# A change to a kernel

A Trainium2 kernel in raw Bass. Each change is traced through the code before it is run; then its result is given, and at the end why.

## The inputs

From the reference program:

~~~python
D_MODEL = 1024
BATCH = 1
SEQ = 512
DEPTH = 2
N_EVEN = (DEPTH + 1) // 2
N_ODD = DEPTH // 2
MLA_HEADS = 8
MLA_Q_RANK = 384
MLA_KV_RANK = 256
MLA_NOPE = 64
MLA_ROPE = 32
MLA_V = 64
MLA_QK = MLA_NOPE + MLA_ROPE
Q_BLOCK = 128
RET_HEADS = 8
RET_DK = 64
RET_DV = 64
RET_CHUNK = 128
RET_DECAY_BASE = 5.0
GLA_HEADS = 4
GLA_DK = 128
GLA_DV = 256
GLA_GATE_RANK = 16
GLA_TAU = 16.0
GLA_CHUNK = 64
D_FF = 2816
CONV_W = 3
ROPE_THETA = 10000.0
EPS = 1e-6
EVEN_SPLIT = (MLA_Q_RANK, MLA_KV_RANK, MLA_ROPE,
              RET_HEADS * RET_DK, RET_HEADS * RET_DK, RET_HEADS * RET_DV, RET_HEADS * RET_DV)
EVEN_IN = MLA_Q_RANK + MLA_KV_RANK + MLA_ROPE + 2 * RET_HEADS * RET_DK + 2 * RET_HEADS * RET_DV
EVEN_OUT = MLA_HEADS * MLA_V + RET_HEADS * RET_DV
ODD_SPLIT = (GLA_HEADS * GLA_DK, GLA_HEADS * GLA_DK, GLA_HEADS * GLA_DV, GLA_HEADS * GLA_DV,
             GLA_GATE_RANK, GLA_GATE_RANK)
ODD_OUT = GLA_HEADS * GLA_DV
D_MIX = D_MODEL
FOX_HEADS = 8
N_GROUPS = 4
def setup_inputs(seed=0):
    out = dict(first_inputs(seed))
    for name, value in second_inputs(seed + 1).items():
        if name != "x":
            out[name + "_2"] = value
    return out
def setup_inputs(seed=0):
    import zlib
    import numpy as np
    out = dict(_drawn_inputs(seed))
    spreads = {}
    factors = {'mla_q_norm': 8.0,
     'mla_kv_norm': 8.0,
     'mla_q_head_norm': 8.0,
     'mla_k_head_norm': 8.0,
     'ret_out_norm': 13.175,
     'gla_b_gate_fwd': 2.996,
     'gla_b_gate_bwd': 3.142,
     'gla_out_norm': 12.255,
     'ffn_conv_b': 2.75,
     's5_a_re_2': 64.0,
     's5_a_im_2': 31.928,
     's5_log_dt_2': 36.304,
     's5_b_re_2': 45.888,
     's5_b_im_2': 49.872,
     's5_c_re_2': 48.296,
     's5_c_im_2': 51.496,
     's5_b_glu_2': 200.0,
     'mlstm_conv_b_2': 48.455,
     'mlstm_i_bias_2': 64.0,
     'moe_b_group_2': 27.109,
     'moe_b_expert_2': 27.149,
     'ffn_norm': 4.205}
    for name, (base, spread) in spreads.items():
        noise = np.random.default_rng([zlib.crc32(name.encode()), seed]).standard_normal(out[name].shape)
        drawn = base * np.exp(spread * noise) if base else spread * noise
        out[name] = jnp.asarray(drawn.astype(out[name].dtype))
    for name, factor in factors.items():
        out[name] = (out[name] * factor).astype(out[name].dtype)
    return out
~~~

## The kernel

This version passes the check below. Parts that the changes do not touch are left out, as marked.

~~~python
from contextlib import ExitStack
import numpy as np
import concourse.bass as bass
from concourse import mybir
ALU = mybir.AluOpType
ACT = mybir.ActivationFunctionType
F32 = mybir.dt.float32
F16 = mybir.dt.float16
U32 = mybir.dt.uint32
I32 = mybir.dt.int32
AX = mybir.AxisListType.X
MUL, ADD, SUB, MAX, MIN = ALU.mult, ALU.add, ALU.subtract, ALU.max, ALU.min
S = 512
D = 1024
KT = 8
FF = 22
# ... lines 17 to 24 left out
ALPHA = 4.0 ** 0.25
# ... lines 26 to 69 left out
    def up(self, *event):
        self.n += 1
        self.at[event] = self.n
        return self.sem, 1
    def dma(self, *event):
        self.n += 16
        self.at[event] = self.n
        return self.sem, 16
    def mark(self, *event):
        self.at[event] = self.n
    def past(self, *event):
        return self.sem, self.at[event]
    def now(self):
        return self.sem, self.n
class Count(Sig):
    def past(self, *event):
        return self.sem, 0
# ... lines 87 to 94 left out
    def wait_ge(self, sem, value):
        if self.seen.get(id(sem), 0) < value:
            self.seen[id(sem)] = value
            self.e.wait_ge(sem, value)
# ... lines 99 to 106 left out
class Kernel:
    def __init__(self, nc, ins, out, ctx):
        self.nc, self.ins, self.out, self.ctx = nc, ins, out, ctx
        self.sems, self.sigs, self.kind = {}, {}, Count
        self.X = self.sb("X", [128, KT, S])
        self.T = self.sb("T", [128, NT, S])
        self.AS = self.sb("AS", [128, 2 * KT, S], F16)
        self.raw = self.sb("raw", [128, 2, SLOT])
        self.WS = self.sb("WS", [128, 2, 2, SLOT], F16)
        self.junk = self.sb("junk", [128, 1024], F16)
        self.cols = self.sb("cols", [128, NCOL])
        self.csts = self.sb("csts", [128, NCST])
# ... lines 119 to 125 stand in the diff
        self.wide8 = self.wide.rearrange("p (t s) -> p t s", t=8)
        self.as_hi = [self.AS[:, i, :] for i in range(KT)]
        self.as_lo = [self.AS[:, KT + i, :] for i in range(KT)]
        self.rows_d = [nc.dram_tensor(f"moe_x{i}", (S, D), F32, kind="Internal").ap() for i in range(2)]
        self.gate_d = nc.dram_tensor("mlstm_gates", (16, S), F32, kind="Internal").ap()
        self.out_d = [nc.dram_tensor(f"moe_y{i}", (16 * 128, D), F32, kind="Internal").ap() for i in range(2)]
    def sb(self, name, shape, dt=F32):
        return self.ctx.enter_context(self.nc.sbuf_tensor(name, shape, dt))
    def s(self, name):
        if name not in self.sigs:
            if name not in self.sems:
                self.sems[name] = self.ctx.enter_context(self.nc.semaphore(name))
            self.sigs[name] = self.kind(self.sems[name])
        return self.sigs[name]
# ... lines 140 to 146 left out
    def col(self, name, i=0, p0=0, p1=128, n=1):
        a = COL[name][0] + i
        return self.cols[p0:p1, a:a + n]
    def cst(self, name, p=128, a=0, n=None):
        c, w = CST[name]
        n = w if n is None else n
        return self.csts[0:p, c + a:c + a + n]
# ... lines 154 to 165 left out
    def weights(self, i):
# ... lines 167 to 205 left out
    e.tensor_scalar(ti, ti, -0.5, 130 + 63.5 + log2n / 2, MUL, ADD).then_inc(*sig.up("half", *event))
# ... lines 207 to 326 left out
def pe_warm(k, e, out, n):
    for _ in range(n):
        e.matmul(out, k.cst("ones"), k.cst("ones"), start=True, stop=True, skip_group_check=True)
# ... lines 330 to 335 left out
    e.activation(out, src, ACT.Ln, scale=1.0 / n, bias=eps).then_inc(*sig.up("ln", *event))
    w.wait_ge(*sig.now())
    e.activation(out, out, ACT.Exp, scale=-0.5).then_inc(*sig.up(*event))
def act_root(e, x, n, eps, sig, *event):
    e.activation(x, x, ACT.Sqrt, scale=1.0 / n, bias=eps).then_inc(*sig.up("root", *event))
# ... lines 341 to 374 left out
    e.tensor_reduce(sm[:, 288:289], sm[:, 256:256 + n], AX, ADD).then_inc(*v.up("sum", tag))
# ... lines 376 to 461 left out
    e.activation(t1, t1, ACT.Exp, scale=-1.0).then_inc(*sig.up("exp", *event))
    w.wait_ge(*sig.now())
    e.activation(t1, t1, ACT.Ln, bias=1.0).then_inc(*sig.up(*event))
# ... lines 465 to 545 left out
def even0_pe(k, e, w):
    m, p, a, v, g = even0_tiles(k), k.s("pe_even0"), k.s("act_even0"), k.s("dve_even0"), k.s("pool_even0")
    PB = k.PB
# ... lines 549 to 642 left out
    def turned(what, j):
# ... lines 644 to 739 left out
def even0_act(k, e, w):
    m, p, a, v, g = even0_tiles(k), k.s("pe_even0"), k.s("act_even0"), k.s("dve_even0"), k.s("pool_even0")
    PB, H = k.PB, k.h
# ... lines 743 to 745 left out
    def normed(i):
        w.wait_ge(*k.s("dve_setup").past("gain"))
        w.wait_ge(*v.past("h", "norm", i))
        e.activation(k.as_hi[i], m.h0[i], ACT.Identity, scale=k.sc[:, 64:65]).then_inc(*a.up("hi", "norm", i))
# ... lines 750 to 786 left out
        e.activation(cos, cos, ACT.Sin, scale=-1.0, bias=k.col("halfpi")).then_inc(*a.up("cos", what))
# ... lines 788 to 845 left out
    def turned(what, j, g):
# ... lines 847 to 854 left out
    def prob(n, u):
# ... lines 856 to 860 left out
        e.activation(m.prob[u][n % 3], PB[MLA_SCORE[n % 2][u]][:, :], ACT.Exp, scale=-1.0, bias=m.low[u][n % 2],
                     accum_out=m.den[u][n % 2]).then_inc(*a.up("prob", n, u))
# ... lines 863 to 929 left out
        e.scalar_tensor_tensor(sin, tmp, -c, sin, MUL, ADD).then_inc(*v.up("rest", what, i))
    w.wait_ge(*v.now())
    e.tensor_scalar(sin, sin, PI_IN, -PI_IN, MIN, MAX).then_inc(*v.up("angle", what))
def even0_dve(k, e, w):
    m, p, a, v, g = even0_tiles(k), k.s("pe_even0"), k.s("act_even0"), k.s("dve_even0"), k.s("pool_even0")
    PB, H = k.PB, k.h
    act = k.normed_parts("even0", 0)
    def normed(i):
        e.scalar_tensor_tensor(m.h0[i], k.x[i], k.col("mix_even", i), m.tmp[2], MUL, MUL).then_inc(*v.up("h", "norm", i))
# ... lines 939 to 995 left out
    for out, name, scale, rest in ((m.qcol, "qhn", -MLA_SCALE, -MLA_SCALE), (m.kcol, "khn", 1.0, 1.0)):
# ... lines 997 to 999 left out
    e.tensor_copy(m.flat, m.ri).then_inc(*v.up("rel", 0))
    w.wait_ge(*v.now())
    e.tensor_scalar(m.flatn, m.flat, -1.0, 0.0, MUL, MAX).then_inc(*v.up("rel", 1))
    e.tensor_scalar(m.flat, m.flat, 0.0, None, MAX).then_inc(*v.up("rel", 2))
# ... lines 1004 to 1032 left out
    def weigh(s, u):
        h, j = 2 * (s // 4) + u, s % 4
        w.wait_ge(*p.past("ret_score", h, j))
        w.wait_ge(*a.past("table", h))
        if s >= 2:
            w.wait_ge(*p.past("ret_value", 2 * ((s - 2) // 4) + u, (s - 2) % 4))
        e.scalar_tensor_tensor(m.st[2 * (s % 2) + u], PB[2 * (s % 2) + u][:, :], 0.125,
                               m.dtab[h % 4][:, 384 - 128 * j:896 - 128 * j], MUL, MUL).then_inc(*v.up("weigh", h, j))
# ... lines 1041 to 1083 left out
        row, r = heads(m.rows[j]), m.kss[:, 8 * j:8 * j + 8].unsqueeze(2)
# ... lines 1085 to 1089 left out
        row, r = heads(m.rows[j]), m.qss[:, 8 * j:8 * j + 8]
# ... lines 1091 to 1125 left out
        e.tensor_copy(m.probT[1][n % 2], PB[1][:, :]).then_inc(*v.up("turn", n))
# ... lines 1127 to 1174 left out
        stage, before = f"ffn{layer}", ("even0", "odd0")[layer]
        up, down = f"w_up{layer}", f"w_down{layer}"
# ... lines 1177 to 1187 left out
EARLY = 16
# ... lines 1189 to 1195 left out
def s5_pe(k, e, w, t):
# ... lines 1197 to 1209 left out
    if t == S5_KERN:
        w.wait_ge(*v.past("s5_out", 3))
        w.wait_ge(*a.past("s5_turn", 0))
        for c in range(4):
            for z in range(2):
                for q in range(4):
                    st = 32 * (4 * c + q)
                    out = k.PB[4][32 * q:32 * q + 32, 128 * c:128 * c + 128].rearrange("p (j o) -> p j o", j=4)
                    x = e.matmul(out, z5.bb[z][:, st:st + 32], z5.out4[z][:, :, st:st + 32], start=z == 0, stop=z == 1,
                                 skip_group_check=True)
# ... lines 1220 to 1227 left out
        e.activation(z5.cs, z5.cs, ACT.Sin, scale=-1.0, bias=k.col("halfpi")).then_inc(*a.up("s5_cos"))
# ... lines 1229 to 1235 left out
def s5_products(k, e, w, t):
    z5 = s5_at(k)
    a, v, p = k.s("act_ffn1"), k.s("dve_ffn1"), k.s("pe_ffn1")
    def drive(s):
        lr, li = (x.unsqueeze(2).to_broadcast([128, 16, 32]) for x in z5.lam[3 - s])
        d0, d1, b0, b1, spare = (by_pair(x) for x in (*z5.drive, *z5.bb, z5.spare))
# ... lines 1242 to 1254 left out
    def out(j):
        lr, li = (x.unsqueeze(2).to_broadcast([128, 16, 32]) for x in z5.lam[j])
        c0, c1, o0, o1, spare = (by_pair(x) for x in (z5.out[0][0], z5.out[1][0], z5.out[0][j], z5.out[1][j], z5.spare))
# ... lines 1258 to 1268 left out
    if t == S5_B:
        zr, zi = (x.unsqueeze(2).to_broadcast([128, 16, 32]) for x in (z5.zr, z5.zi))
        b0, b1, br, bi, spare = (by_pair(x) for x in (*z5.bb, z5.br, z5.bi, z5.spare))
# ... lines 1272 to 1430 left out
def ffn_act(k, e, w, layer):
# ... lines 1432 to 1451 left out
    for t in range(2 * FF):
# ... lines 1453 to 1457 left out
        if t % 2 == 0:
# ... lines 1459 to 1462 left out
            e.activation(c, k.PB[t % 4][:, :], ACT.Identity, scale=m.tap[(t // 4) % 2][:, 1, i % 2:i % 2 + 1],
                         bias=k.col(f"cb{layer}", i)).then_inc(*a.up("conv", i))
# ... lines 1465 to 1496 left out
def ffn_dve(k, e, w, layer):
# ... lines 1498 to 1506 left out
    def total(g):
        a0, a1 = ((0, EARLY), (EARLY, FF))[g]
# ... lines 1509 to 1511 left out
        e.tensor_reduce(k.small[:, 288:289], k.small[:, 256 + a0:256 + a1], AX, ADD).then_inc(*v.up("sum", "hid", g))
# ... lines 1513 to 1619 left out
    return k.PB[b[0 if q in (1, 2) else 1]][:, 256 * (q // 2):256 * (q // 2) + 256]
# ... lines 1621 to 1641 left out
    PB = k.PB
# ... lines 1643 to 1784 left out
    PB, H = k.PB, k.h
# ... lines 1786 to 1886 left out
    PB, H = k.PB, k.h
# ... lines 1888 to 1957 left out
                    e.tensor_copy(new, ps).then_inc(*v.up("S", h, n, d))
# ... lines 1959 to 1963 left out
                    e.scalar_tensor_tensor(new, old, m.dec[h][d][:, c:c + 1], ps, MUL, ADD).then_inc(*v.up("S", h, n, d))
# ... lines 1965 to 1969 left out
                e.tensor_reduce(k.small[:, 288:289], k.small[:, 256:264], AX, ADD).then_inc(*v.up("sum", "mix"))
# ... lines 1971 to 2028 left out
def pe_layernorm(k, e, w, layer):
# ... lines 2030 to 2039 left out
    for n in range(2):
        for j in range(4):
            x = e.matmul(k.PB[7][32 * j:32 * j + 32, :], m.gwr[:, 4 * n + j, :], k.x[4 * n + j], start=n == 0, stop=n == 1,
                         skip_group_check=True)
# ... lines 2044 to 2071 left out
def dve_layernorm(k, e, w, layer):
# ... lines 2073 to 2075 left out
    e.tensor_reduce(m.fold, k.cst("ident").rearrange("p (j e) -> p e j", j=4), AX, ADD).then_inc(*v.up("fold"))
# ... lines 2077 to 2080 left out
    w.wait_ge(*p.past("shift"))
    e.tensor_tensor(m.bias, k.PB[2][:, 0:20], k.col(f"mb{layer}", n=20), ADD).then_inc(*v.up("shift"))
# ... lines 2083 to 2085 left out
def pool_layernorm(k, e, w, layer, *done):
# ... lines 2087 to 2090 left out
    row = 2 * layer
    e.dma_start(k.T[:, 47, 0:160], k.ins[f"w_route{layer}"]).then_inc(*k.s("in_route").dma(layer))
    e.iota(m.slot.bitcast(I32), [[1, S]], base=0, channel_multiplier=0).then_inc(*g.up("slot_int"))
    w.wait_ge(*g.now())
    e.tensor_copy(m.slot, m.slot.bitcast(I32)).then_inc(*g.up("slot"))
# ... lines 2096 to 2101 left out
    e.memset(m.xT[0][0:64, :], 0.0).then_inc(*g.up("zero"))
# ... lines 2103 to 2108 left out
    e.tensor_scalar(m.tok16, m.tok, -2048.0, None, ADD).then_inc(*g.up("tok16"))
    e.tensor_scalar(m.own, m.num, 64.0, -1.0, MUL, ADD).then_inc(*g.up("own"))
    e.dma_start(k.out_d[layer][64 * NU - 64:64 * NU, :], m.xT[0][0:64, :]).then_inc(*k.s("out_zero").dma(layer))
# ... lines 2112 to 2117 stand in the diff
        vv = [k.t(8 + i) for i in range(4)]
        u = [k.t(i) for i in range(16, 20)]
        cum, c, t2, one = (k.t(i, 0, 8) for i in (20, 26, 27, 41))
# ... lines 2121 to 2125 left out
        low, den, inv = ([k.small[:, a + 4 * i:a + 4 * i + 4] for i in range(2)] for a in (224, 248, 312))
# ... lines 2127 to 2130 left out
        sums, totals, tmp = (k.small[:, a:a + 2] for a in (288, 290, 292))
        hi = [k.t(i).bitcast(F16)[:, 0:S] for i in (36, 37, 39)] + k.as_hi[3:]
        lo = [k.t(i).bitcast(F16)[:, S:2 * S] for i in (36, 37, 39)] + k.as_lo[3:]
# ... lines 2134 to 2137 left out
def s5_at(k):
    class At:
        mag, r, kk, cs, sn, f4, mag4 = (k.small[:, 16 * i:16 * i + 16] for i in range(1, 8))
# ... lines 2141 to 2147 left out
        spare, drive = k.t(0), [k.t(1), k.t(2)]
# ... lines 2149 to 2152 left out
        turn = [(k.t(21), k.t(22)), (k.t(28), k.t(33)), (k.t(12), k.t(13)), (k.t(23), k.t(40))]
# ... lines 2154 to 2198 left out
def even1_pe(k, e, w):
    m, z5 = even1_at(k), s5_at(k)
    p, a, v, g = k.s("pe_even1"), k.s("act_even1"), k.s("dve_even1"), k.s("pool_even1")
    PB = k.PB
# ... lines 2203 to 2272 left out
    def observe(c):
        w.wait_ge(*v.past(*(("y", c - 1) if c else ("s5_x", 1, 3))))
        for j in range(4):
            for q in range(4):
                rows = slice(32 * q, 32 * q + 32)
                o = 128 * c + 32 * j
                e.matmul(PB[7][rows, 128 * j:S], z5.kern[rows, o:o + 32], m.u[c][rows, 0:S - 128 * j], start=j == 0, stop=False,
                         skip_group_check=True)
# ... lines 2281 to 2314 left out
        if bank in FOX_OUT:
            w.wait_ge(*v.past("divide", 6 + FOX_OUT.index(bank)))
        elif bank in FOX_TURN:
# ... lines 2318 to 2338 left out
def even1_act(k, e, w):
    m, z5 = even1_at(k), s5_at(k)
    p, a, v, g = k.s("pe_even1"), k.s("act_even1"), k.s("dve_even1"), k.s("pool_even1")
    PB = k.PB
# ... lines 2343 to 2349 left out
        e.activation(co, co, ACT.Sin, scale=-6.283184, bias=k.col("halfpi")).then_inc(*a.up("cos", q))
        e.activation(si, si, ACT.Sin, scale=6.283184).then_inc(*a.up("sines", q))
# ... lines 2352 to 2395 left out
    def prob(h, i):
# ... lines 2397 to 2402 left out
        e.activation(m.prob[i][:, 0:n], PB[fox_score_bank(h, i)][:, 0:n], ACT.Exp, scale=-1.0,
                     bias=m.low[h % 2][:, i:i + 1], accum_out=m.den[h % 2][:, i:i + 1]).then_inc(*a.up("prob", h, i))
# ... lines 2405 to 2465 left out
def even1_dve(k, e, w):
    m, z5 = even1_at(k), s5_at(k)
    p, a, v, g = k.s("pe_even1"), k.s("act_even1"), k.s("dve_even1"), k.s("pool_even1")
    PB = k.PB
# ... lines 2470 to 2555 left out
        e.tensor_copy(m.probT[i % 2][:, 0:n], PB[FOX_TURN[i % 2]][:, 0:n]).then_inc(*v.up("turn", h, i))
# ... lines 2557 to 2587 left out
    for h in range(8):
# ... lines 2589 to 2608 left out
        if h == 5:
            w.wait_ge(*k.s("act_junk").past("even1", "y", 3))
            e.tensor_reduce(m.sums[:, 0:1], k.small[:, 256:260], AX, ADD).then_inc(*v.up("sum", "y"))
            e.tensor_reduce(m.sums[:, 1:2], k.small[:, 256:264], AX, ADD).then_inc(*v.up("sum", "mix"))
# ... lines 2613 to 2618 left out
def even1_pool(k, e, w):
# ... lines 2620 to 2630 left out
    w.wait_ge(*v.past("sum", "mix"))
    e.partition_all_reduce(m.totals, m.sums, 128, bass.bass_isa.ReduceOp.add).then_inc(*g.up("total", "mix"))
    pool_ahead(k, e, w, "w_out_even_2", range(8))
    pool_layernorm(k, e, w, 0, p.past("back", 3), v.past("lo", "mix", KT - 1))
NE, NU, NB = 16, 32, 16
# ... lines 2636 to 2641 stand in the diff
LAST_OUT = ("w_out_even_2", "w_out_odd_2")
def moe_slots(k, layer):
    i = place(LAST_OUT[layer], 7)[0]
# ... lines 2645 to 2649 left out
def slot(n, u):
    return 2 * (n % 2) + u
def experts(n):
    return (2 * ORDER[n], 2 * ORDER[n] + 1) if ORDER[n] < NE // 2 else None
def sp_moe_up(k, e, w, layer, n, u):
    s, x = slot(n, u), experts(n)[u]
    e.dma_start(moe_slots(k, layer)[0][s], k.ins[f"moe_up{layer}"][128 * x:128 * x + 128, :]).then_inc(
        *k.s(f"in_up{s}").dma(layer, n))
def sp_moe_down(k, e, w, layer, n, u):
    s, x = slot(n, u), experts(n)[u]
# ... lines 2660 to 2673 left out
def moe_at(k, layer):
    class At:
        stage, row = f"moe{layer}", 2 * layer + 1
        gu, dn = moe_slots(k, layer)
        xg = [k.flat(36 + 2 * i, 38 + 2 * i, 1024) for i in range(2)]
        xT = [k.flat(40 + 2 * i, 42 + 2 * i, 1024) for i in range(2)]
        hid, sl, hT = ([k.T[:, t, 256 * i:256 * i + 256] for i in range(2)] for t in (44, 45, 46))
        wr = k.T[:, 47, 0:160].rearrange("p (k e) -> p k e", k=8)
        slot = k.t(48)
        rcol = k.small[:, 156:160]
        ln_rows = [k.X[:, 2 * i:2 * i + 2, :].rearrange("p a b -> p (a b)") for i in range(2)]
        xrow = k.wide.rearrange("p (q d) -> p q d", q=4)
        xflat = k.X[:, :, :].rearrange("p a b -> p (a b)")
        onehot = xflat[:, 0:2048].bitcast(F16).rearrange("p (k s) -> p k s", k=8)
        yst = [k.X[:, 4 + 2 * i:6 + 2 * i, :].rearrange("p a b -> p (a b)") for i in range(2)]
# ... lines 2689 to 2691 left out
        both = k.T[:, 49, 194:258].rearrange("p (q e) -> p q e", q=4)
        more, end, far, one16 = (k.T[:, 49, a:a + 16] for a in (258, 274, 290, 306))
        at, over = (k.T[:, 49, a:a + 64].rearrange("p (q e) -> p q e", q=4) for a in (322, 386))
        pos, rel, w_f = k.T[:, 49, 450:458], k.T[:, 49, 458:466], k.T[:, 49, 466:482]
        fold, gwr = k.T[:, 46, 0:32], k.T[:, 46, 64:320].rearrange("p (k e) -> p k e", k=8)
        bias, parts = k.T[:, 46, 320:340], k.t(44)
        ml, rest, cum64 = (k.T[:, 47, a:a + 64].rearrange("p (q e) -> p q e", q=4) for a in (160, 224, 288))
        before = k.T[:, 46, 384:448].rearrange("p (q e) -> p q e", q=4)
        fresh, cum = k.T[:, 47, 400:416], k.T[:, 47, 416:432]
        own, fresh64 = k.T[:, 47, 432:448], k.T[:, 47, 448:512]
        cmp_ = k.T[:, 45, 0:16 * (NU - NE)].rearrange("p (b e) -> p b e", b=NU - NE)
        lg = k.small[:, 0:80].rearrange("p (a b) -> p a b", a=4)
        top0, group, pen, less = k.small[:, 80:84], *(k.small[:, a:a + 16] for a in (84, 100, 116))
        top1, top2, many, den, w1, w2 = (k.small[:, a:a + 4] for a in (132, 136, 140, 144, 148, 152))
        pos_i, w_i, x_i = (k.small[:, o:o + n].bitcast(U32) for o, n in ((256, 8), (264, NU - NE), (288, NB)))
# ... lines 2707 to 2717 stand in the diff
    m = moe_at(k, layer)
    p, a, v = (k.s(f"{n}_{m.stage}") for n in ("pe", "act", "dve"))
    for q in (0, 2, 1, 3):
        w.wait_ge(*a.past("row", q, 1))
        e.dma_start(k.rows_d[layer][128 * q:128 * q + 128, :], m.xrow[:, q, :]).then_inc(*k.s(f"out_row{q}").dma(layer))
    for n in range(NB):
        if n + 2 < NB and experts(n + 2):
# ... lines 2725 to 2727 left out
        if n == 6:
            w.wait_ge(*p.past("ids", 12))
            for i in range(2):
                e.dma_start(m.ln_rows[i], k.ins["ln_rows"][4 * i + 2 * layer, :].partition_broadcast(128)).then_inc(
                    *k.s(f"in_ln{i}").dma(layer))
        if n > 0:
            sp_moe_out(k, e, w, layer, n - 1)
            if n + 1 < NB and experts(n + 1):
# ... lines 2736 to 2743 stand in the diff
    w.wait_ge(*k.s(f"act_{m.stage}").past("down", b))
    w.wait_ge(*k.s(f"dve_{m.stage}").past("down", b))
    o = 128 * ORDER[b]
    if b == LONE:
        for u in range(2):
            e.dma_start(k.out_d[layer][o:o + 64, 512 * u:512 * u + 512], m.yst[b % 2][64 * u:64 * u + 64, 0:512]).then_inc(
                *k.s(f"out_y{b % 2}").dma(layer, b))
    else:
        e.dma_start(k.out_d[layer][o:o + 128, :], m.yst[b % 2]).then_inc(*k.s(f"out_y{b % 2}").dma(layer, b))
def moe_pe(k, e, w, layer):
    m = moe_at(k, layer)
    p, a, v, g = (k.s(f"{n}_{m.stage}") for n in ("pe", "act", "dve", "pool"))
    PB = k.PB
    def row(q, half):
        if half:
            w.wait_ge(*a.past("row", q, 0))
        pe_moe_row(k, e, w, layer, q, half)
# ... lines 2761 to 2768 left out
    e.matmul(m.upto[:, 16:64], k.cst("ones"), m.before[:, 0:3, :].rearrange("p q e -> p (q e)"), start=False, stop=True,
             skip_group_check=True)
    e.matmul(m.all_, k.cst("ones"), m.before[:, 3, :], start=True, stop=True, skip_group_check=True).then_inc(*p.up("count"))
    row(1, 1)
    row(3, 1)
    def ids(r, b0, b1):
        w.wait_ge(*v.past("match", r, 7, 128 if b1 - b0 == 1 else S))
# ... lines 2776 to 2781 left out
    def turn(b):
        w.wait_ge(*k.s(f"in_x{b % 2}").past(layer, b))
        for half in range(2):
            if b:
                w.wait_ge(*(v if half else a).past("turn", b - 1))
# ... lines 2787 to 2810 left out
    def down_lone():
# ... lines 2812 to 2816 left out
        for c in range(2):
            for u in range(2):
                r, n = slice(64 * u, 64 * u + 64), 1024 * c + 512 * u
                x = e.matmul(PB[5][r, :], m.hT[b % 2][:, 64 * c:64 * c + 64], m.dn[s][:, n:n + 512], start=c == 0, stop=c == 1,
                             skip_group_check=True)
# ... lines 2822 to 2824 left out
    def up(b):
        for u in range(2):
            w.wait_ge(*k.s(f"in_up{slot(b, u)}" if experts(b) else f"in_more_up{slot(b, u)}").past(layer, b))
        w.wait_ge(*a.past("turn", b))
        w.wait_ge(*v.past("turn", b))
        if b >= 2:
            w.wait_ge(*v.past("hid", b - 2))
        for c in range(KT):
            for u in range(2):
                r = slice(64 * u, 64 * u + 64)
                x = e.matmul(PB[2 + b % 2][r, :], m.xT[b % 2][:, 128 * c + 64 * u:128 * c + 64 * u + 64],
                             m.gu[slot(b, u)][:, 512 * c:512 * c + 512], start=c == 0, stop=c == KT - 1,
                             skip_group_check=True)
        x.then_inc(*p.up("up", b))
# ... lines 2839 to 2845 left out
    def down(b):
        w.wait_ge(*v.past("hT", b))
        for u in range(2):
            w.wait_ge(*k.s(f"in_down{slot(b, u)}" if experts(b) else f"in_more_down{slot(b, u)}").past(layer, b))
        for half in range(2):
            if b:
                w.wait_ge(*(v if half else a).past("down", b - 1))
# ... lines 2853 to 2860 left out
            x.then_inc(*p.up("down", b, half))
# ... lines 2862 to 2864 left out
    pe_warm(k, e, PB[0][:, 0:128], 8)
    ids(0, 1, 4)
    pe_warm(k, e, PB[0][:, 0:128], 18)
    turn(0)
    for b in range(NB):
# ... lines 2870 to 2876 left out
        if b + 1 < NB:
# ... lines 2878 to 2881 left out
            down(b - 1)
        if b == LONE:
# ... lines 2884 to 2899 stand in the diff
    PB = k.PB
    w.wait_ge(*k.s(f"pe_{MIXER[layer]}").past("rstd"))
    e.activation(m.rcol, PB[6][:, :].rearrange("p (q c) -> p q c", q=4)[:, :, 0], ACT.Copy).then_inc(*a.up("rcol"))
    w.wait_ge(*a.now())
    for half in range(2):
        for q in (0, 2, 1, 3):
            w.wait_ge(*p.past("row", q, half))
            e.activation(m.xrow[:, q, 512 * half:512 * half + 512], PB[q][:, :], ACT.Identity, scale=m.rcol[:, q:q + 1]).then_inc(
                *a.up("row", q, half))
# ... lines 2909 to 2913 left out
    def turn(b):
# ... lines 2915 to 2917 left out
        else:
            w.wait_ge(*k.s("out_zero").past(layer))
        for i in range(4):
            c = 8 * (m.row - 1) + i
            e.activation(m.xT[b % 2][:, 128 * i:128 * i + 128], PB[0][:, 128 * i:128 * i + 128], ACT.Identity,
                         scale=k.col("lng", c), bias=k.col("lnb", c)).then_inc(*a.up("turn", b))
    def down(b):
        w.wait_ge(*p.past("down", b, 0))
        if b >= 2:
            w.wait_ge(*k.s(f"out_y{b % 2}").past(layer, b - 2))
        e.activation(m.yst[b % 2][:, 0:512], PB[5][:, :], ACT.Copy).then_inc(*a.up("down", b))
# ... lines 2929 to 2933 left out
    def down_lone():
        w.wait_ge(*p.past("down", LONE))
        w.wait_ge(*k.s(f"out_y{LONE % 2}").past(layer, LONE - 2))
        e.activation(m.yst[LONE % 2][0:64, 0:512], PB[5][0:64, :], ACT.Copy).then_inc(*a.up("down", LONE))
    turn(0)
    for b in range(NB):
        silu(b, 128 if b == LONE else 256)
        if b + 1 < NB:
            turn(b + 1)
        if b == LONE + 1:
            down_lone()
        elif b > 0:
# ... lines 2946 to 2959 stand in the diff
        e.activation(m.junk, m.z[q], ACT.Square, bias=m.neg[:, q:q + 1], accum_out=m.var[:, q:q + 1]).then_inc(
# ... lines 2961 to 2975 stand in the diff
            e.activation(k.as_hi[i], k.x[i], ACT.Identity, scale=s).then_inc(*a.up("hi", "x", i))
def moe_dve(k, e, w, layer):
    m = moe_at(k, layer)
    p, a, v, g = (k.s(f"{n}_{m.stage}") for n in ("pe", "act", "dve", "pool"))
    PB = k.PB
    def wide(a, n=4):
        return a.unsqueeze(2).to_broadcast([128, 4, n])
    def first(n, src, mx, eq, cum, fresh):
# ... lines 2984 to 2986 left out
        e.tensor_tensor(eq, src, wide(mx, src.shape[2]), ALU.is_equal).then_inc(*v.up("equal", n))
# ... lines 2988 to 2991 left out
        e.scalar_tensor_tensor(flat, cum, 1.0, flat, ALU.is_equal, MUL).then_inc(*v.up("first", n))
# ... lines 2993 to 2995 left out
    w.wait_ge(*k.s(f"dve_{MIXER[layer]}").past("shift"))
    e.tensor_tensor(m.lg, by4(PB[5][:, 0:80]), m.bias.unsqueeze(1).to_broadcast([128, 4, 20]), ADD).then_inc(*v.up("lg"))
# ... lines 2998 to 3005 left out
    e.scalar_tensor_tensor(m.rest, pairs[0], -FAR, m.ml, MUL, ADD).then_inc(*v.up("rest"))
    first(2, m.rest, m.top2, pairs[1], cum64, m.fresh64)
    w.wait_ge(*v.now())
    e.tensor_tensor(m.both, pairs[0], pairs[1], ADD).then_inc(*v.up("both"))
    w.wait_ge(*v.now())
    e.tensor_tensor(m.before[:, 1, :], m.both[:, 0, :], m.both[:, 1, :], ADD).then_inc(*v.up("before", 1))
    e.tensor_copy(m.before[:, 0, :], m.both[:, 0, :]).then_inc(*v.up("before", 0))
    w.wait_ge(*v.now())
    e.tensor_tensor(m.before[:, 2, :], m.before[:, 1, :], m.both[:, 2, :], ADD).then_inc(*v.up("before", 2))
    w.wait_ge(*v.now())
    e.tensor_tensor(m.before[:, 3, :], m.before[:, 2, :], m.both[:, 3, :], ADD).then_inc(*v.up("before", 3))
# ... lines 3017 to 3056 left out
                e.tensor_scalar(m.rel, m.pos, float(512 * r), None, SUB).then_inc(*v.up("rel", r))
# ... lines 3058 to 3065 left out
    def turn(b):
# ... lines 3067 to 3069 left out
        else:
            w.wait_ge(*k.s("out_zero").past(layer))
        for i in range(4):
            c = 8 * (m.row - 1) + 4 + i
            e.tensor_scalar(m.xT[b % 2][:, 512 + 128 * i:640 + 128 * i], PB[1][:, 128 * i:128 * i + 128], k.col("lng", c),
                            k.col("lnb", c), MUL, ADD).then_inc(*v.up("turn", b))
    def down(b):
        w.wait_ge(*p.past("down", b, 1))
        if b >= 2:
            w.wait_ge(*k.s(f"out_y{b % 2}").past(layer, b - 2))
        e.tensor_copy(m.yst[b % 2][:, 512:1024], PB[6][:, :]).then_inc(*v.up("down", b))
# ... lines 3081 to 3096 left out
    e.scalar_tensor_tensor(m.w1, m.den, 1.0, m.many, ADD, MUL).then_inc(*v.up("weight", 0))
    w.wait_ge(*v.now())
    e.reciprocal(m.w1, m.w1).then_inc(*v.up("weight", 1))
    w.wait_ge(*v.now())
    e.tensor_tensor(m.w2, m.w1, m.den, MUL).then_inc(*v.up("weights"))
# ... lines 3102 to 3107 left out
    def turned(b, n):
        w.wait_ge(*p.past("turn_hid", b))
        if b >= 2:
            w.wait_ge(*p.past("down", b - 2))
        e.tensor_copy(m.hT[b % 2][:, 0:n], PB[4][:, 0:n]).then_inc(*v.up("hT", b))
    def down_lone():
# ... lines 3114 to 3119 stand in the diff
            ids(4 * IDS_AFTER[b], 4 * IDS_AFTER[b] + 4)
        if b + 1 < NB:
            turn(b + 1)
# ... lines 3123 to 3126 left out
        turned(b, 128 if b == LONE else 256)
        if b >= 8:
            q, n = (b - 8) // 2, b % 2
            w.wait_ge(*k.s(f"in_ln{n}").past(layer))
            if n:
# ... lines 3132 to 3138 stand in the diff
            match((b + 1) // 2, 4 * ((b + 1) % 2), 4 * ((b + 1) % 2) + 4)
    down(NB - 1)
    def normed(q):
# ... lines 3142 to 3165 stand in the diff
    for i in range(KT):
        if i in (2, 4):
            x_odd(i + 3)
# ... lines 3169 to 3173 left out
def moe_pool(k, e, w, layer):
    m = moe_at(k, layer)
    p, a, v, g = (k.s(f"{n}_{m.stage}") for n in ("pe", "act", "dve", "pool"))
    def load_x(b):
        if b < NB:
            w.wait_ge(*v.past("ids", ORDER[b]))
# ... lines 3180 to 3183 left out
            at = bass.IndirectOffsetOnAxis(m.x_i[:, ORDER[b]:ORDER[b] + 1], 0)
            e.indirect_dma_start(m.xg[b % 2], None, k.rows_d[layer], at, bounds_check=S - 1, oob_is_err=False).then_inc(
# ... lines 3186 to 3188 left out
    def more(n, u):
        return bass.IndirectOffsetOnAxis(m.w_i[:, 2 * ORDER[n] - NE + u:2 * ORDER[n] - NE + u + 1], 0)
    for b in range(NB):
        load_x(b + 2)
        if b + 2 < NB and not experts(b + 2):
            w.wait_ge(*v.past("w_i"))
            w.wait_ge(*p.past("up", b))
            for u in range(1 if b + 2 == LONE else 2):
                s = slot(b + 2, u)
                e.indirect_dma_start(m.gu[s], None, k.ins[f"moe_up{layer}"], more(b + 2, u), bounds_check=128 * NE - 1,
                                     oob_is_err=False).then_inc(*k.s(f"in_more_up{s}").dma(layer, b + 2))
        if b and b + 1 < NB and not experts(b + 1):
            w.wait_ge(*p.past("down", b - 1))
            for u in range(1 if b + 1 == LONE else 2):
                s = slot(b + 1, u)
# ... lines 3204 to 3212 stand in the diff
            e.indirect_dma_start(m.y[2 * q + i], None, k.out_d[layer], at).then_inc(*k.s(f"in_y{2 * q + i}").dma(layer))
def odd1_at(k):
    class At:
# ... lines 3216 to 3219 left out
        tap = [k.small[:, 32 + 16 * i:48 + 16 * i].rearrange("p (j t) -> p j t", j=4) for i in range(2)]
# ... lines 3221 to 3224 left out
        ac = k.small[:, 0:32].rearrange("p (j h) -> p j h", j=4)
        dd = [k.wide8[:, i, :] for i in range(3)]
        sel = k.wide[0:20, 3 * S:8 * S]
# ... lines 3228 to 3230 left out
        den = [k.T[0:r, 40, 128 * i:128 * i + 128] for i, r in enumerate(rows)]
        floor = [k.T[0:r, 40, 256 + 128 * i:384 + 128 * i] for i, r in enumerate(rows)]
# ... lines 3233 to 3243 left out
def odd1_pe(k, e, w):
    m, p, a, v, g = odd1_at(k), k.s("pe_odd1"), k.s("act_odd1"), k.s("dve_odd1"), k.s("pool_odd1")
    PB = k.PB
# ... lines 3247 to 3281 left out
    def value(n):
# ... lines 3283 to 3290 left out
        e.matmul(b[:, lo:S], m.vv[:, j, 128 * h:128 * h + 128], st[:, lo:S], start=j == 0, stop=j == 3,
                 skip_group_check=True).then_inc(*p.up("value", n))
# ... lines 3293 to 3331 left out
def odd1_act(k, e, w):
    m, p, a, v, g = odd1_at(k), k.s("pe_odd1"), k.s("act_odd1"), k.s("dve_odd1"), k.s("pool_odd1")
    PB, name = k.PB, "w_in_odd_2"
# ... lines 3335 to 3337 left out
    for t in range(16):
# ... lines 3339 to 3341 left out
        e.activation(m.qk[t], PB[t % 4][:, :], ACT.Identity, scale=m.tap[(t // 4) % 2][:, 3, t % 4:t % 4 + 1],
                     bias=k.col("mcb", t)).then_inc(*a.up("conv", t))
# ... lines 3344 to 3357 left out
    e.activation(m.en, m.t1, ACT.Exp, scale=-1.0).then_inc(*a.up("en"))
# ... lines 3359 to 3397 left out
def odd1_dve(k, e, w):
    m, p, a, v, g = odd1_at(k), k.s("pe_odd1"), k.s("act_odd1"), k.s("dve_odd1"), k.s("pool_odd1")
    PB, name = k.PB, "w_in_odd_2"
# ... lines 3401 to 3463 left out
    def add(n):
# ... lines 3465 to 3470 left out
        e.tensor_tensor(m.acc[h % 2][:, lo:S], m.acc[h % 2][:, lo:S], m.st[j - 1][:, lo:S], ADD).then_inc(*v.up("acc", n))
# ... lines 3472 to 3504 left out
    dve_out(k, e, w, "odd1", "w_out_odd_2", k.given_parts("odd1", "mix"), "mean")
    dve_layernorm(k, e, w, 1)
# ... lines 3507 to 3513 stand in the diff
        pool_ahead(k, e, w, name, [t])
    pool_ahead(k, e, w, name, range(16, 20))
# ... lines 3516 to 3525 left out
    for i, (h0, h1) in enumerate(((8, 8 + EARLY_HEADS), (8 + EARLY_HEADS, 16))):
# ... lines 3527 to 3739 left out
        up = a["ffn_w_up"][l]
# ... lines 3741 to 3744 left out
        up = np.concatenate([a["moe_w_gate_2"][l], a["moe_w_up_2"][l]], 2).reshape(16, 8, 128, 512)
        out[f"moe_up{l}"] = np.ascontiguousarray(up.transpose(0, 2, 1, 3)).reshape(16 * 128, 4096)
        down = a["moe_w_down_2"][l].reshape(16, 2, 128, 1024)
# ... lines 3748 to 3782 left out
~~~

## The check

Each version is built for the chip and then run in the instruction-level simulator with its race detector on. The run must end, and the outputs must be finite and agree with the reference within bounds. A version can fail by a data race, a semaphore race, a deadlock, NaN or inf, wrong values, a read of memory that it has not written, or a refusal by the build. The simulator fills memory that was never written with NaN and refuses most reads of bytes that still belong to an earlier tile.

## Change 1, to the kernel above

~~~diff
--- before.py
+++ after.py
@@ -119,7 +119,8 @@
         self.small = self.sb("small", [128, 320])
         self.sc = self.sb("sc", [128, 96])
         self.wf = self.sb("wf", [128, 64])
-        self.PB = [ctx.enter_context(nc.psum_tensor(f"PB{i}", [128, S], F32)) for i in range(8)]
+        self.PS = ctx.enter_context(nc.psum_tensor("PB", [128, 8 * S], F32))
+        self.PB = [self.PS[:, S * i:S * i + S] for i in range(8)]
         self.x = [self.X[:, i, :] for i in range(KT)]
         self.h = [self.T[:, 42 + i, :] for i in range(KT)]
         self.wide = self.AS[:, :, :].rearrange("p a b -> p (a b)").bitcast(F32)
@@ -2112,6 +2113,9 @@
     w.wait_ge(*k.s("in_route").past(layer))
     e.tensor_tensor(m.gwr[:, :, 0:20], m.wr, k.col("lng", 8 * row, n=8).unsqueeze(2).to_broadcast([128, 8, 20]), MUL).then_inc(
         *g.up("gain_route"))
+    for u in range(2):
+        o = 128 * ORDER[NB - 1] + 64 * u
+        e.dma_start(k.out_d[layer][o:o + 64, :], m.xT[0][0:64, :]).then_inc(*k.s("out_zero").dma(layer))
 def even1_at(k):
     class At:
         fq, fk = [k.t(i) for i in range(4)], [k.t(4 + i) for i in range(4)]
@@ -2636,6 +2640,7 @@
 ORDER = (0, 1, 2, 15, 3, 4, 14, 5, 6, 13, 7, 8, 12, 9, 11, 10)
 LONE = 3
 IDS_AFTER = {1: 3, 3: 1, 5: 2}
+MINE = 6
 MIXER = ("even1", "odd1")
 FAR = 1e30
 NEVER = 1e4
@@ -2707,11 +2712,18 @@
         upto, all_ = k.PB[6][:, 0:64], k.PB[6][:, 64:80]
         y = [k.flat(2 * i, 2 * i + 2, 1024) for i in range(8)]
         z = [k.flat(16 + 2 * q, 18 + 2 * q, 1024) for q in range(4)]
+        mine = [k.T[:, 47, 128 * i:128 * i + 128] for i in range(2)]
+        mineT, spare = slot, k.T[:, 47, 256:384]
+        blocks = [k.PS[:, 1024 * q:1024 * q + 1024] for q in range(4)]
+        turned = [k.PS[:, :].rearrange("p (q c) -> p q c", q=4)[:, :, 512 * (i % 2) + 64 * (i - i % 2):512 * (i % 2) + 64 * (i - i % 2) + 128]
+                  for i in range(8)]
         junk = k.flat(24, 26, 1024)
-        mu, var, neg = (k.small[:, o:o + 4] for o in (80, 84, 92))
+        mu, var, neg, shift = (k.small[:, o:o + 4] for o in (80, 84, 92, 96))
     return At
 def by4(a):
     return a.rearrange("p (a b) -> p a b", a=4)
+def by_block(a):
+    return a.rearrange("p (q c) -> p q c", q=4)
 def by_group(a):
     return a.rearrange("p q (g e) -> p q g e", g=4)
 def moe_sp(k, e, w, layer):
@@ -2736,8 +2748,8 @@
                 w.wait_ge(*p.past("down", n - 1))
                 for u in range(2):
                     sp_moe_down(k, e, w, layer, n + 1, u)
-    sp_moe_out(k, e, w, layer, NB - 1)
     w.wait_ge(*p.past("down", NB - 1))
+    w.wait_ge(*k.s("in_y7").past(layer))
     sp_load(k, e, w, place(LAST_OUT[layer], 7)[0] + 3)
 def sp_moe_out(k, e, w, layer, b):
     m = moe_at(k, layer)
@@ -2884,16 +2896,47 @@
             turn_hid_lone()
         else:
             turn_hid(b)
+        if 0 <= b - MINE < 4:
+            w.wait_ge(*v.past("mine", b - MINE))
+            c = 128 * (b - MINE)
+            e.transpose(PB[7][:, c:c + 128], m.mine[b % 2], k.cst("ident")).then_inc(*p.up("mine", b - MINE))
     down(NB - 1)
-    w.wait_ge(*v.past("sum", 0))
-    pe_warm(k, e, PB[0][:, 384:512], 16)
+    def rest(q):
+        w.wait_ge(*v.past("rest", q, 1))
+        if q == 0:
+            w.wait_ge(*a.past("turn", NB - 1))
+            w.wait_ge(*v.past("turn", NB - 1))
+        if q == 2:
+            w.wait_ge(*a.past("down", NB - 1))
+        if q == 3:
+            w.wait_ge(*v.past("mineT"))
+        for half in range(2):
+            e.matmul(PB[2 * q + half], k.cst("ident"), m.xrow[:, q, 512 * half:512 * half + 512], start=True, stop=False,
+                     skip_group_check=True)
+    def own(q):
+        w.wait_ge(*a.past("down", NB - 1))
+        w.wait_ge(*v.past("down", NB - 1))
+        w.wait_ge(*v.past("mineT"))
+        for half in range(2):
+            x = e.matmul(PB[2 * q + half], m.mineT[:, 128 * q:128 * q + 128],
+                         m.yst[(NB - 1) % 2][:, 512 * half:512 * half + 512], start=False, stop=True, skip_group_check=True)
+        x.then_inc(*p.up("rest", q))
+    rest(0)
+    rest(1)
+    own(0)
+    own(1)
+    for q in (2, 3):
+        rest(q)
+        own(q)
     for q in range(4):
-        if q:
-            pe_warm(k, e, PB[0][:, 384:512], 5)
-        w.wait_ge(*v.past("z", q))
-        for i in range(KT):
-            e.transpose(PB[i][:, 128 * q:128 * q + 128], m.z[q][:, 128 * i:128 * i + 128], k.cst("ident")).then_inc(
-                *p.up("out", q, i))
+        w.wait_ge(*v.past("sum", q))
+        pe_warm(k, e, PB[2 * q][:, 0:128], 6)
+        w.wait_ge(*(v if q == 3 else a).past("z", q))
+        for half in range(2):
+            for i in range(half, KT, 2):
+                x = e.transpose(PB[2 * q + half][:, 64 * (i - half):64 * (i - half) + 128], m.z[q][:, 128 * i:128 * i + 128],
+                                k.cst("ident"))
+            x.then_inc(*p.up("out", q, half))
 def moe_act(k, e, w, layer):
     m = moe_at(k, layer)
     p, a, v, g = (k.s(f"{n}_{m.stage}") for n in ("pe", "act", "dve", "pool"))
@@ -2946,14 +2989,10 @@
             down(b - 1)
     e.preload_act_table_set(ROOT)
     down(NB - 1)
-    def weigh(q):
-        w.wait_ge(*k.s(f"in_y{2 * q}").past(layer))
-        w.wait_ge(*v.past("weights"))
-        e.activation(m.y[2 * q], m.y[2 * q], ACT.Identity, scale=m.w1[:, q:q + 1]).then_inc(*a.up("weigh", q))
-    weigh(0)
+    def normed(q):
+        w.wait_ge(*v.past("shift", q))
+        e.activation(m.z[q], m.z[q], ACT.Identity, scale=m.var[:, q:q + 1], bias=m.shift[:, q:q + 1]).then_inc(*a.up("z", q))
     for q in range(4):
-        if q < 3:
-            weigh(q + 1)
         w.wait_ge(*v.past("sum", q))
         e.activation(m.neg[:, q:q + 1], m.mu[:, q:q + 1], ACT.Copy, scale=-1.0 / D).then_inc(*a.up("mean", q))
         w.wait_ge(*a.now())
@@ -2961,15 +3000,17 @@
             *a.up("square", q))
         w.wait_ge(*a.now())
         act_root(e, m.var[:, q:q + 1], D, k.col("eps5"), a, q)
+        if q:
+            normed(q - 1)
     if m.row < 3:
         s = k.sc[:, 68 + m.row:69 + m.row]
     w.wait_ge(*k.s("dve_setup").past("gain"))
     for j in range(2):
-        w.wait_ge(*k.s(f"out_y{j}").past(layer, NB - 1 - (NB - 1 - j) % 2))
+        w.wait_ge(*k.s(f"out_y{j}").past(layer, NB - 2 - (NB - 2 - j) % 2))
     for i in range(KT):
         if i % 2 == 0:
-            w.wait_ge(*p.past("out", 3, i))
-            e.activation(k.x[i], PB[i][:, :], ACT.Identity, scale=k.col("lng", 8 * m.row + i),
+            w.wait_ge(*p.past("out", 3, 0))
+            e.activation(by_block(k.x[i]), m.turned[i], ACT.Identity, scale=k.col("lng", 8 * m.row + i),
                          bias=k.col("lnb", 8 * m.row + i)).then_inc(*a.up("x", i))
         if m.row < 3:
             w.wait_ge(*(v if i % 2 else a).past("x", i))
@@ -3114,6 +3155,15 @@
         w.wait_ge(*p.past("down", LONE))
         w.wait_ge(*k.s(f"out_y{LONE % 2}").past(layer, LONE - 2))
         e.tensor_copy(m.yst[LONE % 2][64:128, 0:512], PB[5][64:128, :]).then_inc(*v.up("down", LONE))
+    def mine(q):
+        c = 128 * (ORDER[NB - 1] % 4)
+        if q >= 2:
+            w.wait_ge(*p.past("mine", q - 2))
+        for j, weight in enumerate((m.w1, m.w2)):
+            e.tensor_scalar(m.spare if j else m.mine[q % 2], m.slot[:, c:c + 128], m.rel[:, 4 * j + q:4 * j + q + 1],
+                            weight[:, q:q + 1], ALU.is_equal, MUL).then_inc(*v.up("mine_part", q, j))
+        w.wait_ge(*v.now())
+        e.tensor_tensor(m.mine[q % 2], m.mine[q % 2], m.spare, ADD).then_inc(*v.up("mine", q))
     for b in range(NB):
         hid(b, 128 if b == LONE else 256)
         if b in IDS_AFTER:
@@ -3132,7 +3182,13 @@
                 w.wait_ge(*v.past("rest", q, 0))
             else:
                 w.wait_ge(*k.s(f"out_row{q}").past(layer))
-            e.tensor_tensor(m.xrow[:, q, :], m.xrow[:, q, :], m.ln_rows[n], ADD if n else MUL).then_inc(*v.up("rest", q, n))
+            a0, a1 = (m.ln_rows[1], m.xrow[:, q, :]) if n else (m.xrow[:, q, :], m.ln_rows[0])
+            e.scalar_tensor_tensor(m.xrow[:, q, :], a0, ALPHA, a1, MUL, ADD if n else MUL).then_inc(*v.up("rest", q, n))
+        if 0 <= b - MINE < 4:
+            mine(b - MINE)
+        if b == MINE + 4:
+            w.wait_ge(*p.past("mine", 3))
+            e.tensor_copy(m.mineT, PB[7][:, :]).then_inc(*v.up("mineT"))
         if b == 0:
             match(3, 0, 8)
         elif b < 5:
@@ -3142,24 +3198,26 @@
         w.wait_ge(*a.past("root", q))
         e.reciprocal(m.var[:, q:q + 1], m.var[:, q:q + 1]).then_inc(*v.up("rstd", q))
         w.wait_ge(*v.now())
-        e.tensor_scalar(m.z[q], m.z[q], m.neg[:, q:q + 1], m.var[:, q:q + 1], ADD, MUL).then_inc(*v.up("z", q))
+        if q < 3:
+            e.tensor_tensor(m.shift[:, q:q + 1], m.neg[:, q:q + 1], m.var[:, q:q + 1], MUL).then_inc(*v.up("shift", q))
+        else:
+            e.tensor_scalar(m.z[q], m.z[q], m.neg[:, q:q + 1], m.var[:, q:q + 1], ADD, MUL).then_inc(*v.up("z", q))
     for q in range(4):
-        a0, a1 = m.y[2 * q], m.y[2 * q + 1]
+        w.wait_ge(*k.s(f"in_y{2 * q}").past(layer))
+        w.wait_ge(*p.past("rest", q))
+        e.scalar_tensor_tensor(m.z[q], m.y[2 * q], m.w1[:, q:q + 1], m.blocks[q], MUL, ADD).then_inc(*v.up("weigh", q))
         w.wait_ge(*k.s(f"in_y{2 * q + 1}").past(layer))
-        w.wait_ge(*a.past("weigh", q))
-        e.scalar_tensor_tensor(a0, a1, m.w2[:, q:q + 1], a0, MUL, ADD).then_inc(*v.up("weigh", q))
-        w.wait_ge(*v.now())
-        w.wait_ge(*v.past("rest", q, 1))
-        e.scalar_tensor_tensor(m.z[q], m.xrow[:, q, :], ALPHA, a0, MUL, ADD, accum_out=m.mu[:, q:q + 1]).then_inc(
+        w.wait_ge(*v.now())
+        e.scalar_tensor_tensor(m.z[q], m.y[2 * q + 1], m.w2[:, q:q + 1], m.z[q], MUL, ADD, accum_out=m.mu[:, q:q + 1]).then_inc(
             *v.up("sum", q))
         if q:
             normed(q - 1)
     normed(3)
     for j in range(2):
-        w.wait_ge(*k.s(f"out_y{j}").past(layer, NB - 1 - (NB - 1 - j) % 2))
+        w.wait_ge(*k.s(f"out_y{j}").past(layer, NB - 2 - (NB - 2 - j) % 2))
     def x_odd(i):
-        w.wait_ge(*p.past("out", 3, i))
-        e.tensor_scalar(k.x[i], PB[i][:, :], k.col("lng", 8 * m.row + i), k.col("lnb", 8 * m.row + i), MUL, ADD).then_inc(
+        w.wait_ge(*p.past("out", 3, 1))
+        e.tensor_scalar(by_block(k.x[i]), m.turned[i], k.col("lng", 8 * m.row + i), k.col("lnb", 8 * m.row + i), MUL, ADD).then_inc(
             *v.up("x", i))
     x_odd(1)
     x_odd(3)
@@ -3204,9 +3262,9 @@
                 e.indirect_dma_start(m.dn[s], None, k.ins[f"moe_down{layer}"], more(b + 1, u), bounds_check=128 * NE - 1,
                                      oob_is_err=False).then_inc(*k.s(f"in_more_down{s}").dma(layer, b + 1))
     w.wait_ge(*v.past("pos_i"))
-    w.wait_ge(*p.past("down", NB - 1))
+    w.wait_ge(*p.past("down", NB - 2))
     for j in range(2):
-        w.wait_ge(*k.s(f"out_y{j}").past(layer, NB - 1 - (NB - 1 - j) % 2))
+        w.wait_ge(*k.s(f"out_y{j}").past(layer, NB - 2 - (NB - 2 - j) % 2))
     for q in range(4):
         for i in range(2):
             at = bass.IndirectOffsetOnAxis(m.pos_i[:, 4 * i + q:4 * i + q + 1], 0)
@@ -3507,7 +3565,7 @@
 def odd1_pool(k, e, w):
     m, p, a, v, g = odd1_at(k), k.s("pe_odd1"), k.s("act_odd1"), k.s("dve_odd1"), k.s("pool_odd1")
     name = "w_in_odd_2"
-    w.wait_ge(*k.s("pe_moe0").past("out", 3, 7))
+    w.wait_ge(*k.s("pe_moe0").past("out", 3, 1))
     e.dma_start(k.flat(41, 42, 512), k.ins["w_mgate"]).then_inc(*k.s("in_mgate").dma("w"))
     e.memset(m.one, 1.0).then_inc(*g.up("one"))
     for t in range(16):
~~~

### Trace

1. Hunks in order.
- The eight PSUM tensors become slices of one `PS` [128, 4096] fp32.
- `pool_layernorm` adds two zero DMAs into `out_d`, on `out_zero`.
- `MINE = 6` is new.
- `moe_at` adds `mine` and `spare` (T[47]), `mineT` (= `slot`, T[48]), `blocks`, `turned` and `shift` (small 96:100).
- SP drops the store of block 15 and adds a wait on `in_y7`.
- PE adds four transposes into PB[7], then `rest`/`own` matmuls over all banks, and regroups the last transposes by bank.
- ACT drops `weigh` and gains `normed`. DVE gains `mine`, the ALPHA factor and a new sum.
- The pool gathers y after `down` 14. The odd1 pool waits on `("out", 3, 1)`.

2. PSUM layout. `PS` is 4096 x 4 = 16384 bytes per partition, all eight banks. `PB[i]` is columns 512i to 512i+511, exactly one bank, so no matmul output crosses a bank. `blocks[q]` spans banks 2q and 2q+1. DVE reads it with y in SBUF as the other tensor, so there is one PSUM tensor input, as the Trainium skill's PSUM page requires; the advanced details page also says one instruction may read several banks.

3. Zero rows. ORDER[15] = 10, so o = 1280 and 1344: 128 rows, each DMA reading `m.xT[0][0:64, :]`. Could `turn(0)` overwrite that source first? ACT and DVE both hold `w.wait_ge(*k.s("out_zero").past(layer))`, and `past` is the last value: 48 for layer 0, 96 for layer 1. No printed wait uses an intermediate value, and the full sum needs all three DMAs. The gather therefore finds zeros for block 10, ordered through ACT/DVE, PE and `down`.

4. `mine` values. c = 128 * (10 % 4) = 256. `rel` is `pos - 512*r`, and block 10 needs r = 2. Matches run as b=0: r=3; b=1,2: r=1; b=3,4: r=2. At b=6, `rel` still holds r = 2, so slots 256 to 383 are rows 1280 to 1407. `w1` and `w2` come from lines printed ahead of the loop helpers.

5. `mine` bytes. T[47] 0:384 covers `wr`, `ml`, `rest` and `cum64`. `wr` feeds `gain_route`; the others are router values used before the matches. `fresh` (400:) and `own` (432:) lie outside. `mine[0]` is rewritten at q=2 after `p.past("mine", 0)`, and `mine[1]` at q=3 after `mine` 1. The add comes after `w.wait_ge(*v.now())`, covering both parts.

6. The PE side. At b=6 PE waits for `mine` 0, which DVE issues after `turned(6)`, needing `turn_hid(6)`, already issued by PE. At b=8 DVE needs PE's `mine` 0 from b=6. At b=10 it needs `mine` 3 from b=9. No cycle. Columns are 0, 128, 256 and 384 of PB[7]. If `ids` uses PB[7], its last DVE read is at b=5, ahead of `mine(0)`. The `mineT` copy overwrites `slot` after DVE's last reads of it at b=9.

7. Residual. n=0 gives xrow * ALPHA * gain; n=1 gives bias * ALPHA + xrow. Together this is ALPHA * (x*g + b), applied once, since the later ALPHA is gone.

8. Banks for `rest`. PB[0], PB[1]: waits on `turn` 15 of ACT and DVE. PB[2], PB[3]: `down(15)` already waited on `hT` 15, downstream of `hid` 15. PB[4] has the same cover. PB[5]: `a.past("down", 15)`. PB[6]: `own(0)` already waited on `v` `down` 15. PB[7]: `mineT`. Every bank gets start=True over 128 partitions and 512 columns, then start=False, so the bits are set and `own` adds. Interleaving rest(0), rest(1), own(0), own(1) uses different banks.

9. `own` computes mineT[slot, token].T @ yst[slot, d], the right orientation. Might empty slots hold NaN, where 0 * NaN spoils everything? `xg` is transposed on PE; stale `xg` rows and weights must be finite. yst[1] is written in both halves by `down(15)`, each after `out_y1` of block 13.

10. Early gather. Pool waits on `down` 14 and on `out_y` for 14 (j=0) and 13 (j=1): 14-14%2 = 14, 14-13%2 = 13. Every DRAM block that is written is complete. The y tiles fill T[0..15] while `down(15)` may still read `dn[2]`, `dn[3]`. `up(15)` is needed by `turn_hid(15)`; the lines placing it before `down(14)` are left out, but DVE `hid` and the loop shape put it ahead. `moe_slots` is left out, so the place of `dn` cannot be checked. Four `gu` slots of 4096 fp32 would fill T[0..31] if kept there; nothing printed shows an overlap of `dn` with T[0..15].

11. Sum and norm. DVE waits on `in_y{2q}` and `rest` q, writes z, waits `v.now()`, and accumulates `mu`. z[q] in T[16..23] is written after all PE expert reads. ACT takes square and root of q, then normed(q-1) needs `shift` q-1, which DVE makes after sum q and `root` q-1. For the last trip ACT issues root(3) before normed(2), so DVE normed(3) is fed. No cycle. z*rstd + neg*rstd equals the old (z+neg)*rstd. `shift` 96:100 overlays `group`, a router temporary.

12. Output transposes. PE waits on `sum` q before warming PB[2q], hence after DVE's read of `blocks[q]`, then on ACT's z (q<3) or DVE's z (q=3). Writes go to column 64*(i-half) of bank 2q+half: i=6 is 384:512, i=7 likewise in the odd bank. `turned[i]` reads 512*(i%2)+64*(i-i%2) with stride 1024, the same place. ACT reads even banks after `("out",3,0)` and DVE odd banks after `("out",3,1)`, so they never share a bank. Both shapes are [128, 4, 128].

13. Removed waits. ACT's `in_y` waits go with `weigh`, and DVE waits on all eight. k.x[6] and k.x[7] overlay yst[1], whose PE reads precede `out`; yst[0]'s DMA is covered by `out_y0` of 14. SP's `in_y7` is fed by the pool, which needs nothing from that SP load. Pool's `w_mgate` load follows the last PE event.

14. Weighing. The riskiest new access is the y gather over T[0..15] ahead of `down(15)`; `w.wait_ge(*p.past("down", NB - 2))` covers it as long as `dn` lies elsewhere, which is unseen. The bank reuse by `rest` is closed by the waits of step 8. No printed line yields a fault, so a pass is forecast.

Verdict before the run: it passes the check (chance of passing: 77 in 100).

### Result

The version failed with a data race.

~~~text
PsumBankConflict: PSUM bank conflict (core 0): PE WRITE(PB) and the earlier Activation READ(PB) both use PSUM bank 0, partitions 0-31, and nothing orders them: the earlier instruction is Activation instruction #1358 and engine PE is only synchronized with Activation instructions through #1356.
Prior Instruction I-14003 : ACT Activation out=[dt.float32@X_set+1024:[[4096, 128], [1, 512]]] in=[dt.float32@PB_set+128:[[4096, 128], [1024, 4], [1, 128]], dt.float32@cols_set+293:[[579, 128], [1, 1]], dt.float32@cols_set+261:[[579, 128], [1, 1]], 0] func=ActivationFunctionType.Identity  update:S[act_moe0]++1
Current Instruction I-9059 :  PE Matmult wait:S[act_moe0]>=124 out=[dt.float32@PB_set:[[4096, 128], [1, 512]]] in=[dt.float16@AS_set:[[8192, 128], [1, 512]], dt.float16@WS_set:[[16384, 128], [1, 128]]] start_tensor_calc=True stop_tensor_calc=False tile_size=(128, 128) tile_position=(0, 0) 
~~~

## Why change 1 failed

Another version passed the same check. Against the failing version (the hunks that bear on the fault; one other is left out):

~~~diff
--- before.py
+++ after.py
@@ -2715,15 +2715,11 @@
         mine = [k.T[:, 47, 128 * i:128 * i + 128] for i in range(2)]
         mineT, spare = slot, k.T[:, 47, 256:384]
         blocks = [k.PS[:, 1024 * q:1024 * q + 1024] for q in range(4)]
-        turned = [k.PS[:, :].rearrange("p (q c) -> p q c", q=4)[:, :, 512 * (i % 2) + 64 * (i - i % 2):512 * (i % 2) + 64 * (i - i % 2) + 128]
-                  for i in range(8)]
         junk = k.flat(24, 26, 1024)
         mu, var, neg, shift = (k.small[:, o:o + 4] for o in (80, 84, 92, 96))
     return At
 def by4(a):
     return a.rearrange("p (a b) -> p a b", a=4)
-def by_block(a):
-    return a.rearrange("p (q c) -> p q c", q=4)
 def by_group(a):
     return a.rearrange("p q (g e) -> p q g e", g=4)
 def moe_sp(k, e, w, layer):
@@ -2928,15 +2924,16 @@
     for q in (2, 3):
         rest(q)
         own(q)
+    w.wait_ge(*v.past("weigh", 0))
+    pe_warm(k, e, PB[0][:, 0:128], 8)
+    w.wait_ge(*v.past("weigh", 3))
     for q in range(4):
-        w.wait_ge(*v.past("sum", q))
-        pe_warm(k, e, PB[2 * q][:, 0:128], 6)
+        if q == 3:
+            pe_warm(k, e, PB[0][:, 384:512], 8)
         w.wait_ge(*(v if q == 3 else a).past("z", q))
-        for half in range(2):
-            for i in range(half, KT, 2):
-                x = e.transpose(PB[2 * q + half][:, 64 * (i - half):64 * (i - half) + 128], m.z[q][:, 128 * i:128 * i + 128],
-                                k.cst("ident"))
-            x.then_inc(*p.up("out", q, half))
+        for i in range(KT):
+            e.transpose(PB[i][:, 128 * q:128 * q + 128], m.z[q][:, 128 * i:128 * i + 128], k.cst("ident")).then_inc(
+                *p.up("out", q, i))
 def moe_act(k, e, w, layer):
     m = moe_at(k, layer)
     p, a, v, g = (k.s(f"{n}_{m.stage}") for n in ("pe", "act", "dve", "pool"))
@@ -3009,8 +3006,8 @@
         w.wait_ge(*k.s(f"out_y{j}").past(layer, NB - 2 - (NB - 2 - j) % 2))
     for i in range(KT):
         if i % 2 == 0:
-            w.wait_ge(*p.past("out", 3, 0))
-            e.activation(by_block(k.x[i]), m.turned[i], ACT.Identity, scale=k.col("lng", 8 * m.row + i),
+            w.wait_ge(*p.past("out", 3, i))
+            e.activation(k.x[i], PB[i][:, :], ACT.Identity, scale=k.col("lng", 8 * m.row + i),
                          bias=k.col("lnb", 8 * m.row + i)).then_inc(*a.up("x", i))
         if m.row < 3:
             w.wait_ge(*(v if i % 2 else a).past("x", i))
@@ -3216,8 +3213,8 @@
     for j in range(2):
         w.wait_ge(*k.s(f"out_y{j}").past(layer, NB - 2 - (NB - 2 - j) % 2))
     def x_odd(i):
-        w.wait_ge(*p.past("out", 3, 1))
-        e.tensor_scalar(by_block(k.x[i]), m.turned[i], k.col("lng", 8 * m.row + i), k.col("lnb", 8 * m.row + i), MUL, ADD).then_inc(
+        w.wait_ge(*p.past("out", 3, i))
+        e.tensor_scalar(k.x[i], PB[i][:, :], k.col("lng", 8 * m.row + i), k.col("lnb", 8 * m.row + i), MUL, ADD).then_inc(
             *v.up("x", i))
     x_odd(1)
     x_odd(3)
~~~

The new layout gives tile i of `k.x` one 128-column piece in each of four banks. `turned[i]` for even i reads banks 0, 2, 4 and 6, so bank 0 is read by `x` 0, 2, 4 and 6.

The ACT loop issues `x` 0, `hi` 0, `hi` 1, then `x` 2. The message's prior instruction writes `X_set+1024` (`k.x[2]`) from `PB_set+128` with step 1024. That is `x` 2, #1358, so #1356 is `hi` 0. PE's wait `S[act_moe0]>=124` covers only through #1356. Its matmul reads `AS_set` offset 0 (`as_hi[0]`) and writes all 512 columns of bank 0, likely as the next stage's first projection. Nothing orders it after `x` 2.

The rule is in the message and the Trainium skill's PSUM page: a TensorE write and a ScalarE read of one bank and quadrant need an order.

Before the change, only `x` 0 read `PB[0]` in this closing loop, and it precedes `hi` 0. The repair returns to one bank per tile in its transposes and in both readers, and guards them with `w.wait_ge(*v.past("weigh", 3))`. This is a cure.

A chip would be harmed: the columns `x` 2 still needs can be overwritten, and a collision gives wrong reads and status 1004.

The trace in hindsight. Step 12 went wrong. It closed the regrouped banks with "so they never share a bank", which compares ACT with DVE only. It assumed that after `("out",3,0)` no PE write follows, and never asked who writes the banks next. Step 13 looked at the next stage only for the pool's load. Step 14 was therefore false in saying "No printed line yields a fault", and it looked for the main risk in the y gather instead of in these banks.

The printed code pointed at it. ACT emits `a.up("hi", "x", i)` inside the same loop as the bank reads, so a tile can be released while later reads remain. `odd1_act` reads `PB[t % 4][:, :]`, so the next projections start in bank 0. The old pairing of `k.x[i]` with `PB[i]` made early release safe; `turned[i]` moves the last ACT read of bank 0 to `x` 6. The exact PE wait is known only from the message.

The odd tiles have the same pattern in banks 1, 3, 5 and 7 on DVE; whether they race is not run. The recounted numbers of the other steps hold, and the trace named no second fault.

To carry over. When a change spreads a result over several PSUM banks, find the last read of each bank and check that the next stage's first write to it waits for that read, especially where per-tile signals release the next stage inside the reading loop.
